# A change to a kernel

A Trainium2 kernel in raw Bass. Each change is traced through the code before it is run; then its result is given, and at the end why.

## The inputs

From the reference program:

~~~python
D_MODEL = 1024
BATCH = 1
SEQ = 256
DEPTH = 2
M_HEADS = 4
M_HEAD_DIM = 256
M_WIDTH = M_HEADS * M_HEAD_DIM
M_CHUNK = 128
CONV_WIDTH = 5
ATT_SLOTS = 8
ATT_HEAD_DIM = 64
ATT_PATTERNS = ((128, 1), (512, 4), (2048, 16))
N_PATTERNS = 3
ATT_HEADS = ATT_SLOTS * N_PATTERNS
ATT_WIDTH = ATT_HEADS * ATT_HEAD_DIM
ATT_OUT = ATT_SLOTS * ATT_HEAD_DIM
D_FF = -(-8 * D_MODEL // (3 * 256)) * 256
DN_ALPHA = (2 * DEPTH) ** 0.25
DN_BETA = (8 * DEPTH) ** -0.25
LN_EPS = 1e-5
NEG = -1e30
IN_SECTIONS = (2 * M_WIDTH, M_WIDTH, M_WIDTH, 4 * M_HEADS, 3 * ATT_WIDTH, 2 * D_MODEL)
N_IN = sum(IN_SECTIONS)
SSM_HEAD_DIM = 64
SSM_HEADS = D_MODEL // SSM_HEAD_DIM
SSM_WIDTH = SSM_HEADS * SSM_HEAD_DIM
SSM_GROUPS = 2
SSM_STATE = 128
SSM_CONV = 7
SSM_CHUNK = 128
ATTN_HEAD_DIM = 64
ATTN_HEADS = D_MODEL // ATTN_HEAD_DIM
ATTN_KV_HEADS = ATTN_HEADS // 4
ATTN_WIDTH = ATTN_HEADS * ATTN_HEAD_DIM
KV_WIDTH = ATTN_KV_HEADS * ATTN_HEAD_DIM
WINDOW = 128
ATTN_BLOCK = 128
def setup_inputs(seed=0):
    out = dict(first_inputs(seed))
    for name, value in second_inputs(seed + 1).items():
        if name != "x":
            out[name + "_2"] = value
    return out
def setup_inputs(seed=0):
    import zlib
    import numpy as np
    out = dict(_drawn_inputs(seed))
    spreads = {}
    factors = {'conv_w': 3.649,
     'conv_b': 64.0,
     'gn_w': 32.603,
     'b_ada': 3.549,
     'conv_b_2': 3.745,
     'attn_sink_2': 8.0,
     'ffn_conv_b_2': 8.0}
    for name, (base, spread) in spreads.items():
        noise = np.random.default_rng([zlib.crc32(name.encode()), seed]).standard_normal(out[name].shape)
        drawn = base * np.exp(spread * noise) if base else spread * noise
        out[name] = __import__('jax').numpy.asarray(drawn.astype(out[name].dtype))
    for name, factor in factors.items():
        out[name] = (out[name] * factor).astype(out[name].dtype)
    return out
~~~

## The kernel

This version passes the check below. Parts that the changes do not touch are left out, as marked.

~~~python
from contextlib import ExitStack
import math
import numpy as np
import concourse.bass as bass
from concourse import mybir
F32 = mybir.dt.float32
F32R = mybir.dt.float32r
ACT = mybir.ActivationFunctionType
ALU = mybir.AluOpType
AX = mybir.AxisListType.X
P = 128
T = 256
TT = T // P
D = 1024
# ... lines 15 to 17 left out
CHUNK = KT * PAIR
# ... lines 19 to 22 left out
MH, MD = 4, 256
# ... lines 24 to 35 left out
ABUF = 3
BANKS = 4
V_ADA, V_NEXT, V_CW = 0, 6 * KT, 8 * KT
# ... lines 39 to 88 left out
def first_block(nc, ctx, A, hT, k):
    def sb(name, shape, dtype=F32):
        return ctx.enter_context(nc.sbuf_tensor(name, shape, dtype))
    def sem(name):
        return ctx.enter_context(nc.semaphore(name))
    ones_d, ones_m, ones1, ident, eps, one = k["ones_d"], k["ones_m"], k["ones1"], k["ident"], k["eps"], k["one"]
    PB, MB = k["PB"], k["MB"]
# ... lines 96 to 120 left out
    def place(name, shape, at, dtype=F32):
        return nc.alloc_sbuf_tensor_at(name, shape, dtype, offset=area + at * KB)
# ... lines 123 to 143 left out
    W = place("W", [P, 3 * T], 76)
# ... lines 145 to 156 left out
    sel = place("sel", [MH, MH, P], 106)
# ... lines 158 to 177 left out
    s_small = sem("small_landed")
# ... lines 179 to 241 left out
        kind, i = step
# ... lines 243 to 256 left out
    def subtract(eng, step, half):
# ... lines 258 to 262 left out
    PIECES = [(0, 0, 0, T), (0, 1, P, T), (1, 0, 0, P), (1, 1, 0, T)]
    PLACE = [0, T, T + P, 2 * T]
    with nc.Fori(0, DEPTH) as layer:
        with nc.Block() as block:
# ... lines 267 to 287 left out
            def _(pe):
# ... lines 289 to 355 left out
                for step in PLAN1:
# ... lines 357 to 404 left out
                    elif kind == "ml_norm":
                        pe.wait_ge(s_mp, i + 1)
                        for d, order in ((0, (0, 1)), (1, (3, 2))):
                            for n, piece in enumerate(order):
                                _, _, t0, t1 = PIECES[piece]
# ... lines 410 to 467 left out
                    elif kind == "w2":
                        pe.wait_ge(s_hid, i + 1)
                        for kt in range(2):
                            hi, lo = split(step, kt)
                            for n in range(KT):
                                m = product(MB[n // 2][:, n % 2 * T:(n % 2 + 1) * T],
# ... lines 474 to 476 left out
                                            skip_group_check=True)
                            m.then_inc(s_used, 1)
            @block.scalar
            def _(act):
                steps = [0]
                def link(ins):
                    steps[0] += 1
                    ins.then_inc(s_act, 1)
                    act.wait_ge(s_act, steps[0])
# ... lines 486 to 499 left out
                for step in PLAN1:
# ... lines 501 to 568 left out
                    elif kind in ("o", "gbr"):
# ... lines 570 to 573 left out
                        act.activation(sth[n % 2][:], PB[b][:].rearrange("p (a t) -> p a t", a=2), ACT.Tanh,
                                       scale=0.5).then_inc(s_tho, 1)
# ... lines 576 to 621 left out
            def _(dve):
                steps = [0]
                def link(ins):
                    steps[0] += 1
                    ins.then_inc(s_dve, 1)
                    dve.wait_ge(s_dve, steps[0])
# ... lines 628 to 630 left out
                def modulate(step):
# ... lines 632 to 634 left out
                    at, to = (V_ADA, mod) if kind == "ada" else (V_NEXT, mod1)
# ... lines 636 to 640 left out
                    dve.tensor_tensor(to[:, 2 * i:2 * i + 2], dots[:], vec[:, at + 2 * i:at + 2 * i + 2],
                                      ALU.add).then_inc(s_ada, 1)
# ... lines 643 to 654 left out
                for step in PLAN1:
# ... lines 656 to 659 left out
                    if kind == "u":
# ... lines 661 to 668 left out
                        for n in range(2):
                            quad = slice(4 * n, 4 * n + 4)
                            dve.wait_ge(s_uh, 2 * i + n + 1)
                            dve.tensor_tensor(u_lo[:, quad, :], cen[:, quad, :], u_hi[:, quad, :].bitcast(F32),
                                              ALU.subtract).then_inc(s_u, 1)
                        dve.wait_ge(s_u, 2 * i + 2)
                        if i == 0:
                            for n in range(AHEAD):
                                rest_weights(n)
                            dve.wait_ge(s_small, 96)
                            dve.wait_ge(s_gw_hi, 1)
                            dve.tensor_tensor(wgate_lo[:], wgate[:], wgate_hi[:].bitcast(F32), ALU.subtract).then_inc(s_gw_lo, 1)
                        link(dve.tensor_scalar(hT[:], hT[:], ALPHA, None, ALU.mult))
                    elif kind == "gate":
                        dve.wait_ge(s_gt, 1)
                        dve.tensor_copy(gtok[:].rearrange("p a g -> p (a g)"), MB[0][:, 0:TT * 16]).then_inc(s_gtc, 1)
# ... lines 685 to 697 left out
                        dve.tensor_tensor(gsrc[:], gate[:, 0::2, :], fcum[:], ALU.subtract).then_inc(s_rows, 1)
# ... lines 699 to 703 left out
                        dve.tensor_tensor(rows[:, :, 1, :], rows[:, :, 0, :], fcum[:], ALU.subtract).then_inc(s_rows, 1)
                    elif kind == "qk":
# ... lines 706 to 710 left out
                        for half in range(2):
                            tile = 2 * i + half
                            dve.tensor_scalar(cacc[:, half, :], zc[:, i % 2, half, 0:T], conv_w(0, tile),
                                              vec[:, V_CB + tile:V_CB + tile + 1], ALU.mult, ALU.add).then_inc(s_dve, 1)
# ... lines 715 to 727 left out
                        scale = 0.5 * (MD ** -0.5 if i < 4 else 1.0)
# ... lines 729 to 731 left out
                        dve.tensor_scalar(qkT[:, 2 * i:2 * i + 2, :], cacc[:], scale, None, ALU.mult).then_inc(s_qk, 1)
# ... lines 733 to 746 left out
                    elif kind == "ml_norm":
# ... lines 748 to 754 left out
                        dve.tensor_tensor(W[:, PLACE[3] + P:PLACE[3] + T], W[:, PLACE[3] + P:PLACE[3] + T],
                                          W[:, PLACE[1]:PLACE[1] + P], ALU.add).then_inc(s_mw, 1)
# ... lines 757 to 771 left out
                    elif kind in ("o", "gbr"):
# ... lines 773 to 786 left out
                        if kind == "gbr" and i == 0:
                            dve.wait_ge(s_hh, 1)
                            dve.tensor_tensor(hm_lo[:], hm[:], hm_hi[:].bitcast(F32), ALU.subtract).then_inc(s_hn, 1)
                    elif kind == "att":
                        if i < 2 * SLOTS:
# ... lines 792 to 795 left out
                            if i >= ABUF:
                                dve.wait_ge(s_at, i - ABUF + 1)
# ... lines 798 to 812 left out
                        if n > 0 and n % 2:
# ... lines 814 to 816 left out
                            dve.tensor_tensor(lo, MB[3][:, j * P:(j + 1) * P].rearrange("p (a b) -> p a b", b=2),
                                              hi.bitcast(F32), ALU.subtract).then_inc(s_o, 1)
# ... lines 819 to 823 left out
                    elif kind == "wb":
# ... lines 825 to 831 left out
                        if i == 1:
                            for n in range(2):
                                quad = slice(4 * n, 4 * n + 4)
                                dve.wait_ge(s_mh, n + 1)
                                dve.tensor_tensor(mix_lo[:, quad, :], mix[:, quad, :], mix_hi[:, quad, :].bitcast(F32),
                                                  ALU.subtract).then_inc(s_ml, 1)
                    elif kind == "wo":
                        b = result(step)
                        for half in range(2):
                            kt = 2 * i + half
                            dve.scalar_tensor_tensor(out=hT[:, kt, :], in0=PB[b][:, half * T:(half + 1) * T],
                                                     scalar=mod[:, 2 * KT + kt:2 * KT + kt + 1], in1=hT[:, kt, :],
                                                     op0=ALU.mult, op1=ALU.add).then_inc(s_pre, 1)
                        dve.wait_ge(s_pre, 2 * i + 2)
                    elif kind == "ln":
                        if i == 1:
                            dve.wait_ge(s_used, 2 * len(MAIN1))
                            for kt in range(KT):
                                dve.scalar_tensor_tensor(out=hT[:, kt, :], in0=MB[kt // 2][:, kt % 2 * T:(kt % 2 + 1) * T],
                                                         scalar=mod[:, 5 * KT + kt:5 * KT + kt + 1], in1=hT[:, kt, :],
                                                         op0=ALU.mult, op1=ALU.add).then_inc(s_pre, 1)
                            dve.wait_ge(s_pre, 2 * KT)
                        dve.wait_ge(s_mean, i + 1)
                        for n in range(2):
                            part = slice(4 * n, 4 * n + 4)
                            mean = NB[i][0][:, 0:T].rearrange("p (o t) -> p o t", o=1).to_broadcast([P, 4, T])
                            dve.tensor_tensor(cen[:, part, :], hT[:, part, :], mean, ALU.subtract).then_inc(s_cen, 1)
# ... lines 859 to 867 left out
                    elif kind == "w3":
# ... lines 869 to 875 left out
                        dve.tensor_tensor(hid_lo[:, 2 * i:2 * i + 2, :], hf[:], hid_hi[:, 2 * i:2 * i + 2, :].bitcast(F32),
                                          ALU.subtract).then_inc(s_hid, 1)
# ... lines 878 to 895 left out
SH, SP, SG, SN = 16, 64, 2, 128
TAPS2, TAPS_FF = 7, 3
XBC = 12
AH, KV = 16, 4
WINDOW = 128
BUCKETS, MAX_DIST = 32, 128
# ... lines 902 to 936 left out
def second_block(nc, ctx, A, hT, k):
    def sb(name, shape, dtype=F32):
        return ctx.enter_context(nc.sbuf_tensor(name, shape, dtype))
    def sem(name):
        return ctx.enter_context(nc.semaphore(name))
    ones_d, ones_g, ident, eps, one = k["ones_d"], k["ones_m"], k["ident"], k["eps"], k["one"]
    PB, MB = k["PB"], k["MB"]
# ... lines 944 to 960 left out
    dtok = sb("dtok", [P, TT, 2 * SH])
    aexp = sb("aexp", [SH, 2])
    cols = sb("cols", [P, 2, TT, 2, SH])
    band = sb("band", [P, AH, 3 * P])
    mx = sb("mx2", [P, ABUF, 2])
    nmx = sb("nmx2", [P, ABUF, 2])
    es = sb("es", [P, ABUF, 2])
    den = sb("den2", [P, ABUF, 2])
    area = -(-nc.sbuf_base // 64) * 64
    ctx.enter_context(nc.sbuf_tensor("area2", [P, (80 * KB + 64) // 4], F32))
# ... lines 971 to 979 stand in the diff
    spl = place("spl", [SH, 2, T], 45)
    acum = place("acum", [SH, 2, T], 47)
    one16 = place("one16", [SH, T], 49)
    yT = place("yT", [P, KT, T], 50)
# ... lines 984 to 986 left out
    vA = place("vA2", [P, TT, KV * 64], 78)
    sq = place("sq2", [P, KT, T], 0)
    grs = place("grs", [P, SG, T], 8)
# ... lines 990 to 1001 left out
    with nc.Block() as block:
        @block.vector
        def _(dve):
# ... lines 1005 to 1007 left out
            dve.memset(ones_g[:], 1.0 * SG / D).then_inc(s_const, 1)
# ... lines 1009 to 1023 left out
    s_small = sem("small2_landed")
# ... lines 1025 to 1038 left out
    s_col = sem("decay_columns_ready")
    s_zc = sem("conv2_input_ready")
    s_cacc = sem("conv2_sum_ready")
    s_cth = sem("conv2_tanh_ready")
    s_xbc = sem("conv2_ready")
    s_cb = sem("cb_done")
    s_cbm = sem("cb_masked")
# ... lines 1046 to 1052 stand in the diff
    s_yT = sem("ssd_output_ready")
    s_zth = sem("z_tanh_ready")
    s_zs = sem("z_silu_ready")
    s_yg = sem("ssd_gated")
    s_ysq = sem("ssd_squares_ready")
# ... lines 1058 to 1078 left out
    PIECES = [(0, 0, 0, T), (0, 1, P, T), (1, 0, 0, P), (1, 1, 0, T)]
    PLACE = [0, T, T + P, 2 * T]
# ... lines 1081 to 1094 left out
    def subtract(eng, step, half):
        eng.wait_ge(s_hi, 2 * CHUNKS2.index(step) + half + 1)
        eng.tensor_tensor(part(w_lo, step, half), raw_half(step, half), part(w_hi, step, half).bitcast(F32),
                          ALU.subtract).then_inc(s_lo_pool if by_pool(step, half) else s_lo_dve, 1)
# ... lines 1099 to 1103 left out
        kind, i = step
# ... lines 1105 to 1110 left out
    with nc.Fori(0, DEPTH) as layer:
        with nc.Block() as block:
            @block.sync
            def _(sp):
                sp.dma_start(vec[:], A["vec2"][layer]).then_inc(s_small, 16)
# ... lines 1116 to 1122 stand in the diff
                        sp.wait_ge(s_lo_dve, by_dve)
                        if by_pool_:
                            sp.wait_ge(s_lo_pool, by_pool_)
                    sp.dma_start(raw[:, c % RING, :], A["stream2"][layer, c]).then_inc(s_landed[c % RING], 16)
                    if c == RING:
                        src = bass.AP(k["bias_rows"].tensor, 0, [[1, P], [2 * T, AH], [1, 3 * P]])
                        sp.dma_start(band[:], src).then_inc(s_bandd, 16)
            @block.tensor
            def _(pe):
# ... lines 1132 to 1195 left out
                for step in PLAN2:
# ... lines 1197 to 1246 left out
                    elif kind == "x_turn":
                        pe.wait_ge(s_xbc, 6)
                        if i == 1:
                            pe.wait_ge(s_col, 1)
                        if i >= 2:
                            pe.wait_ge(s_xtok, i - 1)
                        tt, t0 = i // 2, i % 2 * 4
                        for b in range(4):
                            m = pe.transpose(MB[2 + i % 2][:, b * P:(b + 1) * P], xbc[:, t0 + b, tt * P:(tt + 1) * P], ident[:])
                        m.then_inc(s_xt, 1)
                    elif kind == "ssd":
                        if i < SH:
                            if i == 0:
# ... lines 1260 to 1276 stand in the diff
                        for g in range(SG):
                            for n in range(4):
                                m = pe.matmul(PB[0][:, g * T:(g + 1) * T], ones_g[:], sq[:, 4 * g + n, :],
                                              start=n == 0, stop=n == 3)
                        m.then_inc(s_yvar, 1)
                    elif kind == "att2":
                        if i == 0:
                            pe.wait_ge(s_yT, SH // 2)
                        if i < SH:
# ... lines 1286 to 1288 left out
                        if TURN <= i < SH + TURN:
# ... lines 1290 to 1303 left out
            def _(act):
                steps = [0]
                def link(ins):
                    steps[0] += 1
                    ins.then_inc(s_act, 1)
                    act.wait_ge(s_act, steps[0])
# ... lines 1310 to 1312 left out
                def round_weights(n):
# ... lines 1314 to 1316 left out
                    for half in range(2):
                        if n >= SPLIT:
                            act.wait_ge(s_used, 2 * (n - SPLIT) + half + 1)
                        act.activation(part(w_hi, CHUNKS2[n], half), raw_half(CHUNKS2[n], half), ACT.Copy).then_inc(s_hi, 1)
                def halves(ap):
                    return ap.rearrange("p (a t) -> p a t", a=2)
                for step in PLAN2:
# ... lines 1324 to 1327 left out
                    if kind == "rms":
# ... lines 1329 to 1333 left out
                        link(act.activation(lnv[:], MB[0][:, 0:T], ACT.Ln, bias=eps[:, 0:1]))
                        act.activation(rstd[:], lnv[:], ACT.Exp, scale=-0.5).then_inc(s_rstd, 1)
                        for n in range(2):
                            act.wait_ge(s_uf, 2 * i + n + 1)
                            act.activation(u_hi[:, 4 * n:4 * n + 4, :], uf[:, 4 * n:4 * n + 4, :], ACT.Copy)\
                               .then_inc(s_uh, 1)
# ... lines 1340 to 1346 stand in the diff
                        link(act.activation(aexp[:], dvec[:, 2:4], ACT.Exp))
                        link(act.activation(spl[:], dtr[:], ACT.Abs))
                        link(act.activation(spl[:], spl[:], ACT.Exp, scale=-1.0))
                        act.activation(spl[:], spl[:], ACT.Ln, bias=one[0:SH, :]).then_inc(s_sp, 1)
                    elif kind == "xbc":
# ... lines 1352 to 1354 left out
                        act.activation(zc[:, n % 2, :, pad:pad + T], halves(PB[b][:]), ACT.Copy).then_inc(s_zc, 1)
                        act.wait_ge(s_cacc, n + 1)
                        act.activation(cth[:], cacc[:], ACT.Tanh, scale=0.5).then_inc(s_cth, 1)
                    elif kind == "ak2":
                        b = result(step)
                        for half in range(2):
                            for lo in (0, 64):
                                ins = act.activation(kT[lo:lo + 64, half::2, :], halves(PB[b][64 * half:64 * half + 64, :]),
                                                     ACT.Copy)
                        ins.then_inc(s_k, 1)
                    elif kind == "av2":
                        b = result(step)
                        act.activation(vA[:], halves(PB[b][:]), ACT.Copy).then_inc(s_v, 1)
                    elif kind == "aq2":
                        b = result(step)
                        dst = qT[:, 2 * i:2 * i + 2, :].rearrange("p a (j t) -> p (a j) t", t=P)[:, :, ::-1]
                        act.activation(dst, PB[b][:].rearrange("p (a t) -> p a t", t=P), ACT.Copy, scale=0.125)\
                           .then_inc(s_q, 1)
                    elif kind == "z":
                        b = result(step)
# ... lines 1375 to 1388 stand in the diff
                    elif kind == "ssd_norm":
                        act.wait_ge(s_yvar, 1)
                        link(act.activation(grs[:], halves(PB[0][:]), ACT.Ln, bias=eps[:, 0:1]))
                        act.activation(grs[:], grs[:], ACT.Exp, scale=-0.5).then_inc(s_yrs, 1)
                        for n in range(2):
                            act.wait_ge(s_yf, n + 1)
                            act.activation(y_hi[:, 4 * n:4 * n + 4, :], yT[:, 4 * n:4 * n + 4, :], ACT.Copy)\
                               .then_inc(s_yh, 1)
                    elif kind == "att2":
                        b = i % ABUF
                        if TURN <= i < SH + TURN:
# ... lines 1400 to 1403 left out
                            act.activation(PT[:].rearrange("p a b -> p (a b)"), MB[2][:], ACT.Copy).then_inc(s_pt, 1)
                        n = i - VALUES
                        if n > 0 and n % 2:
                            kv, j, _ = unit(n)
                            act.wait_ge(s_av, n + 1)
                            act.activation(o_hi[:, 2 * kv:2 * kv + 2, j * P:(j + 1) * P][:, :, ::-1],
                                           halves(MB[3][:, 0:2 * P]), ACT.Copy).then_inc(s_oh, 1)
                        if i < SH:
                            act.wait_ge(s_am, i + 1)
                            act.activation(es[:, b, :], es[:, b, :], ACT.Exp)
                            for odd in range(2):
                                ins = act.activation(S[:, b, odd, :], S[:, b, odd, :], ACT.Exp,
                                                     bias=nmx[:, b, odd:odd + 1], accum_out=den[:, b, odd:odd + 1])
                            ins.then_inc(s_ae, 1)
                    elif kind == "wg":
# ... lines 1419 to 1421 left out
                        act.activation(zf[:, i % 2, :, padf:padf + T], halves(PB[b][:]), ACT.Copy).then_inc(s_zf, 1)
                    elif kind == "wu":
# ... lines 1424 to 1426 left out
                        act.activation(hid_hi[:, 2 * i:2 * i + 2, :], hf[:], ACT.Copy).then_inc(s_hidh, 1)
            @block.vector
            def _(dve):
                steps = [0]
                def link(ins):
                    steps[0] += 1
                    ins.then_inc(s_dve, 1)
                    dve.wait_ge(s_dve, steps[0])
                def halves(ap):
                    return ap.rearrange("p (a t) -> p a t", a=2)
                def convolve(out, x, weight, bias, tile, taps, tiles):
                    for half in range(2):
                        dve.tensor_scalar(out[:, half, :], x[:, half, 0:T], column(weight + tile + half),
                                          column(bias + tile + half), ALU.mult, ALU.add).then_inc(s_dve, 1)
                        steps[0] += 1
                    for tap in range(1, taps):
                        for half in range(2):
                            dve.wait_ge(s_dve, steps[0] - 1)
                            ins = dve.scalar_tensor_tensor(
                                out=out[:, half, :], in0=x[:, half, tap:tap + T],
                                scalar=column(weight + tap * tiles + tile + half), in1=out[:, half, :],
                                op0=ALU.mult, op1=ALU.add)
# ... lines 1449 to 1452 left out
                    return ins
                def rest_weights(n):
                    if n < len(CHUNKS2):
                        for half in range(2):
# ... lines 1457 to 1463 stand in the diff
                        for n in due(CHUNKS2, step):
                            rest_weights(n)
                    if kind == "rms":
                        dve.wait_ge(s_rstd, i + 1)
# ... lines 1468 to 1473 left out
                        for n in range(2):
                            quad = slice(4 * n, 4 * n + 4)
                            dve.wait_ge(s_uh, 2 * i + n + 1)
                            dve.tensor_tensor(u_lo[:, quad, :], uf[:, quad, :], u_hi[:, quad, :].bitcast(F32),
                                              ALU.subtract).then_inc(s_u, 1)
                        dve.wait_ge(s_u, 2 * i + 2)
                        if i == 0:
# ... lines 1481 to 1483 left out
                            dve.tensor_tensor(wdt_lo[:], wdt[:], wdt_hi[:].bitcast(F32), ALU.subtract).then_inc(s_dw_lo, 1)
                    elif kind == "dt":
                        dve.wait_ge(s_dt, 1)
                        dve.tensor_copy(dtok[:].rearrange("p a g -> p (a g)"), MB[1][:, 0:TT * 2 * SH]).then_inc(s_dtc, 1)
                        dve.wait_ge(s_dtt, 1)
                        for d in range(2):
                            ins = dve.tensor_scalar(dtr[:, d, :], MB[2][0:SH, d * T:(d + 1) * T], dvec[:, d:d + 1], None, ALU.add)
# ... lines 1491 to 1493 left out
                        link(dve.scalar_tensor_tensor(out=dtr[:], in0=dtr[:], scalar=0.0, in1=spl[:], op0=ALU.max, op1=ALU.add))
                        for d in range(2):
                            ins = dve.tensor_scalar(spl[:, d, :], dtr[:, d, :], aexp[:, d:d + 1], -1.0, ALU.mult, ALU.mult)
                        link(ins)
                        for d, way in ((0, slice(None)), (1, slice(None, None, -1))):
                            ins = dve.tensor_tensor_scan(acum[:, d, way], one16[:], spl[:, d, way], 0.0, ALU.mult, ALU.add)
# ... lines 1500 to 1506 stand in the diff
                        convolve(cacc, zc[:, n % 2], V2_CW, V2_CB, 2 * i, TAPS2, XBC).then_inc(s_cacc, 1)
                        dve.wait_ge(s_cacc, n + 1)
                        dve.wait_ge(s_cth, n + 1)
                        link(dve.scalar_tensor_tensor(out=cacc[:], in0=cth[:], scalar=1.0, in1=cacc[:],
                                                      op0=ALU.add, op1=ALU.mult))
                        dve.tensor_scalar(xbc[:, 2 * i:2 * i + 2, :], cacc[:], 0.5, None, ALU.mult).then_inc(s_xbc, 1)
                        dve.wait_ge(s_xbc, n + 1)
                    elif kind == "cb":
                        dve.wait_ge(s_cb, 1)
                        for g in range(SG):
                            for (d, s, t0, t1), at in zip(PIECES, PLACE):
                                ins = dve.tensor_tensor(cbm[:, g, at:at + t1 - t0], MB[g][:, s * T + t0:s * T + t1],
                                                        tri[:, at:at + t1 - t0], ALU.mult)
                        ins.then_inc(s_cbm, 1)
                        dve.wait_ge(s_cbm, 1)
                        dve.wait_ge(s_col, 1)
                    elif kind == "z":
                        dve.wait_ge(s_zth, i + 1)
# ... lines 1525 to 1552 stand in the diff
                            dve.scalar_tensor_tensor(out=yT[:, pair, :], in0=xbc[:, pair, :], scalar=column(V2_D + pair),
                                                     in1=MB[2 + pair % 2][:, 0:T], op0=ALU.mult, op1=ALU.add).then_inc(s_yT, 1)
                    elif kind == "ssd_gate":
                        dve.wait_ge(s_yT, KT)
                        dve.wait_ge(s_zs, 4)
# ... lines 1558 to 1560 left out
                    elif kind == "ssd_norm":
# ... lines 1562 to 1568 left out
                        for n in range(2):
                            quad = slice(4 * n, 4 * n + 4)
                            dve.wait_ge(s_yh, n + 1)
                            dve.tensor_tensor(y_lo[:, quad, :], yT[:, quad, :], y_hi[:, quad, :].bitcast(F32),
                                              ALU.subtract).then_inc(s_yn, 1)
                    elif kind == "att2":
                        if i < SH:
# ... lines 1576 to 1580 left out
                            if i >= ABUF:
                                dve.wait_ge(s_at, i - ABUF + 1)
# ... lines 1583 to 1588 left out
                            dve.tensor_tensor(es[:, b, :], sink, mx[:, b, :], ALU.subtract).then_inc(s_am, 1)
# ... lines 1590 to 1598 left out
                        if n > 0 and n % 2:
# ... lines 1600 to 1602 left out
                            dve.tensor_tensor(lo, halves(MB[3][:, 0:2 * P]), hi.bitcast(F32), ALU.subtract).then_inc(s_o, 1)
# ... lines 1604 to 1612 left out
                    elif kind == "wu":
# ... lines 1614 to 1621 left out
                        dve.tensor_tensor(hid_lo[:, 2 * i:2 * i + 2, :], hf[:], hid_hi[:, 2 * i:2 * i + 2, :].bitcast(F32),
                                          ALU.subtract).then_inc(s_hid, 1)
# ... lines 1624 to 1637 left out
def epilogue(nc, A, hT, k):
    with ExitStack() as own:
        def sb(name, shape):
            return own.enter_context(nc.sbuf_tensor(name, shape, F32))
        def sem(name):
            return own.enter_context(nc.semaphore(name))
        sq, lnv, rstd, w = sb("f_sq", [P, KT, T]), sb("f_lnv", [P, T]), sb("f_rstd", [P, T]), sb("f_w", [P, KT])
        s_w, s_sq, s_var, s_ln, s_rstd, s_y, s_out = (
            sem(n) for n in ("final_weight_landed", "final_squares_ready", "final_mean_done", "final_log_ready",
                             "final_rstd_ready", "final_ready", "output_stored"))
        with nc.Block() as block:
            @block.sync
            def _(sp):
                sp.dma_start(w[:], A["final"]).then_inc(s_w, 16)
                for n in range(2):
                    sp.wait_ge(s_y, 4 * n + 4)
                    sp.dma_start(A["out"][:, 4 * n:4 * n + 4, :], sq[:, 4 * n:4 * n + 4, :]).then_inc(s_out, 16)
                sp.wait_ge(s_out, 32)
# ... lines 1656 to 1663 left out
            def _(act):
# ... lines 1665 to 1667 left out
                act.activation(lnv[:], k["PB"][0][:, 0:T], ACT.Ln, bias=k["eps"][:, 0:1]).then_inc(s_ln, 1)
                act.wait_ge(s_ln, 1)
                act.activation(rstd[:], lnv[:], ACT.Exp, scale=-0.5).then_inc(s_rstd, 1)
            @block.vector
            def _(dve):
                dve.wait_ge(s_w, 16)
                dve.wait_ge(s_rstd, 1)
                for kt in range(KT):
                    dve.scalar_tensor_tensor(out=sq[:, kt, :], in0=hT[:, kt, :], scalar=w[:, kt:kt + 1], in1=rstd[:],
                                             op0=ALU.mult, op1=ALU.mult).then_inc(s_y, 1)
def prologue(nc, ctx, A, hT, k):
    with ExitStack() as own:
# ... lines 1680 to 1682 left out
        def sem(name):
            sems.append(own.enter_context(nc.semaphore(name)))
            return sems[-1]
        x, cen, sq = sb("x", [P, KT, T]), sb("x_cen", [P, KT, T]), sb("x_sq", [P, KT, T])
        c, lnv, rstd = sb("c", [P, D]), sb("x_lnv", [P, T]), sb("x_rstd", [P, T])
        w, bias = sb("w_mod", [P, KT, CHUNK]), sb("b_mod", [P, 2 * KT])
# ... lines 1689 to 1693 left out
        s_w = [sem(f"x_weights_landed{i}") for i in range(KT)]
        s_mod = sem("x_modulation_done")
        onehot, rel, bias_row = sb("onehot", [BUCKETS + 1, 2 * T]), sb("rel", [BUCKETS + 1, AH]), sb("bias_row", [AH, 2 * T])
        s_row, s_rowc, s_rowd = sem("bias_row_projected"), sem("bias_row_copied"), sem("bias_row_stored")
        psum = k["PB"]
        with nc.Block() as block:
            @block.sync
            def _(sp):
                sp.dma_start(x[:], A["xT"]).then_inc(s_in, 16)
                sp.dma_start(c[:], A["c"].to_broadcast([P, D])).then_inc(s_in, 16)
                sp.dma_start(k["ident"][:], A["ident"]).then_inc(s_in, 16)
                sp.dma_start(bias[:], A["vec1"][0, :, V_ADA:V_ADA + 2 * KT]).then_inc(s_in, 16)
                sp.dma_start(onehot[:], A["onehot"]).then_inc(s_in, 16)
                sp.dma_start(rel[0:BUCKETS, :], A["rel"]).then_inc(s_in, 16)
                for i in range(KT):
                    sp.dma_start(w[:, i, :], A["first_ada"][i]).then_inc(s_w[i], 16)
                sp.wait_ge(s_rowc, 1)
                sp.dma_start(k["bias_rows"], bias_row[:]).then_inc(s_rowd, 16)
                sp.wait_ge(s_rowd, 16)
            @block.tensor
            def _(pe):
# ... lines 1715 to 1723 left out
                pe.matmul(psum[2][0:AH, :], rel[:], onehot[:], start=True, stop=True).then_inc(s_row, 1)
            @block.scalar
            def _(act):
# ... lines 1727 to 1732 left out
                act.activation(lnv[:], psum[1][:, 0:T], ACT.Ln, bias=k["eps"][:, 0:1]).then_inc(s_ln, 1)
                act.wait_ge(s_ln, 1)
                act.activation(rstd[:], lnv[:], ACT.Exp, scale=-0.5).then_inc(s_rstd, 1)
            @block.vector
            def _(dve):
                dve.memset(k["ones_d"][:], 1.0 / D).then_inc(s_const, 1)
# ... lines 1739 to 1742 left out
                dve.memset(rel[BUCKETS:BUCKETS + 1, :], 1.0).then_inc(s_const, 1)
                dve.wait_ge(s_mean, 1)
                mean = psum[0][:, 0:T].rearrange("p (o t) -> p o t", o=1).to_broadcast([P, KT, T])
                dve.tensor_tensor(cen[:], x[:], mean, ALU.subtract).then_inc(s_cen, 1)
# ... lines 1747 to 1754 left out
                for i in range(KT):
                    dve.wait_ge(s_w[i], 16)
# ... lines 1757 to 1768 left out
def build(nc, A, parts=2):
    with ExitStack() as ctx:
# ... lines 1771 to 1773 left out
             "ident": sb("ident", [P, P]), "eps": sb("eps", [P, 1]), "one": sb("one", [P, 1])}
        hT = sb("hT", [P, KT, T])
        k["PB"] = [ctx.enter_context(nc.psum_tensor(f"projected{i}", [P, 2 * T], F32)) for i in range(BANKS)]
        k["MB"] = [ctx.enter_context(nc.psum_tensor(f"mixed{i}", [P, 2 * T], F32)) for i in range(4)]
# ... lines 1778 to 1788 left out
        s_out = ctx.enter_context(nc.semaphore("output_stored"))
        with nc.Block() as block:
            @block.sync
            def _(sp):
                sp.dma_start(A["out"], hT[:]).then_inc(s_out, 16)
                sp.wait_ge(s_out, 16)
def columns(w, width=PAIR):
    layers, r, cols = w.shape
    w = w.reshape(layers, r // P, P, cols // width, width // P, P).transpose(0, 3, 2, 4, 1, 5)
    return w.reshape(layers, cols // width, P, r // P * width)
def rows_of(w, tiles=2):
    layers, r, cols = w.shape
# ... lines 1801 to 1808 left out
    return np.where(np.concatenate(pieces, axis=1), 0.0, NEG).astype(np.float32)
# ... lines 1810 to 1818 left out
    return np.concatenate(out, axis=1).astype(np.float32)
def triangle_table():
    return (mask_table() == 0.0).astype(np.float32)
def bucket_table():
    rel = np.arange(-T + 1, T + 1)
    half, exact = BUCKETS // 2, BUCKETS // 4
    n = np.abs(rel)
    far = exact + (np.log(np.maximum(n, 1).astype(np.float32) / exact) / np.float32(math.log(MAX_DIST / exact))
                   * (half - exact)).astype(np.int32)
    bucket = np.where(rel > 0, half, 0) + np.where(n < exact, n, np.minimum(far, half - 1))
    table = np.zeros((BUCKETS + 1, 2 * T), np.float32)
    table[bucket, np.arange(2 * T)] = n <= WINDOW
    table[BUCKETS] = np.where(n <= WINDOW, 0.0, NEG)
    return table
def layout(inputs):
    a = {n: np.asarray(v) for n, v in inputs.items()}
    w = a["w_in"]
    cut = np.cumsum([0, D, D, D, D, 16, 1536, 1536, 1536, 2 * D])
    part = {n: w[:, :, cut[m]:cut[m + 1]] for m, n in enumerate(("q", "k", "v", "o", "gate", "aq", "ak", "av", "gbr"))}
    ada = a["w_ada"].transpose(0, 2, 1).reshape(DEPTH, 3 * KT, 2, P, D).transpose(0, 1, 3, 2, 4)
    chunks = {"ada": ada.reshape(DEPTH, 3 * KT, P, CHUNK), "qk": columns(w[:, :, 0:2 * D]), "v": columns(part["v"]),
              "aq": columns(part["aq"]), "ak": columns(part["ak"]), "av": columns(part["av"]),
              "o": columns(part["o"]), "gbr": columns(part["gbr"]), "wa": columns(a["w_a"]),
              "wb": columns(a["w_b"], 512), "wo": columns(a["w_out"]), "w1": columns(a["w1"]),
              "w3": columns(a["w3"]), "w2": rows_of(a["w2"])}
    chunks["ada_next"] = np.roll(chunks["ada"][:, :KT], -1, axis=0)
# ... lines 1845 to 1852 stand in the diff
               "wo2": rows_of(a["w_out_2"]), "wg": columns(up[:, :, 0:FF]), "wu": columns(up[:, :, FF:2 * FF]),
               "wd": rows_of(a["w_down_2"])}
    vec2 = [tiled(a[n]) for n in ("norm1_w_2", "conv_w_2", "conv_b_2")]
    vec2 += [tiled(np.repeat(a["d_skip_2"], SP, axis=1))]
    vec2 += [tiled(a[n]) for n in ("ssm_norm_w_2", "norm2_w_2", "ffn_conv_w_2", "ffn_conv_b_2")]
    vec2 += [np.broadcast_to(a["attn_sink_2"][:, None, :], (DEPTH, P, AH))]
    out = {
        "stream2": in_order(chunks2, CHUNKS2),
# ... lines 1861 to 1867 stand in the diff
        "ident": np.eye(P, dtype=np.float32),
        "mask": mask_table(), "dist": distance_table(), "sel": sel,
        "first_ada": chunks["ada"][0, :KT],
        "stream1": in_order(chunks, CHUNKS1),
        "vec1": np.concatenate([tiled(v) for v in vec], axis=2),
# ... lines 1873 to 1875 left out
    return {n: np.ascontiguousarray(v) for n, v in out.items()}
def kernel(**inputs):
# ... lines 1878 to 1880 left out
    arrays, A = {}, {}
    for name, a in layout(inputs).items():
        arrays[f"in_{name}_dram"] = a
        A[name] = nc.dram_tensor(f"in_{name}_dram", a.shape, mybir.dt.from_np(a.dtype), kind="ExternalInput").ap()
    A["out"] = nc.dram_tensor("out_dram", (P, KT, T), F32, kind="ExternalOutput").ap()
# ... lines 1886 to 1888 left out
~~~

## The check

Each version is built for the chip and then run in the instruction-level simulator with its race detector on. The run must end, and the outputs must be finite and agree with the reference within bounds. A version can fail by a data race, a semaphore race, a deadlock, NaN or inf, wrong values, a read of memory that it has not written, or a refusal by the build. The simulator fills memory that was never written with NaN and refuses most reads of bytes that still belong to an earlier tile.

## Change 1, to the kernel above

~~~diff
--- before.py
+++ after.py
@@ -971,9 +971,8 @@
     def place(name, shape, at, dtype=F32):
         return nc.alloc_sbuf_tensor_at(name, shape, dtype, offset=area + at * KB)
     xbc = place("xbc", [P, XBC, T], 0)
-    xtok = place("xtok", [P, TT, D], 12)
+    xtok = [place("xtok_fwd", [P, TT, D], 12), place("xtok_bwd", [P, TT, D], 26)]
     cbm = place("cbm", [P, SG, 3 * T], 20)
-    sel = place("sel2", [SH, SH, P], 26)
     tri = place("tri", [P, 3 * T], 34)
     W = place("W2", [P, ABUF, 3 * T], 37)
     dtr = place("dtr", [SH, 2, T], 43)
@@ -1046,7 +1045,6 @@
     s_xt = sem("x_turned")
     s_xtok = sem("x_tokens_ready")
     s_bc = sem("decay_spread")
-    s_ex = sem("decay_exponents_ready")
     s_ee = sem("decay_exps_ready")
     s_w = sem("ssd_weights_ready")
     s_y = sem("ssd_values_done")
@@ -1116,7 +1114,6 @@
                 sp.dma_start(wdt[:], A["wdt"][layer]).then_inc(s_small, 16)
                 sp.dma_start(dvec[:], A["dvec"][layer]).then_inc(s_small, 16)
                 sp.dma_start(tri[:], A["tri"]).then_inc(s_small, 16)
-                sp.dma_start(sel[:], A["sel2"]).then_inc(s_small, 16)
                 for c in range(len(CHUNKS2)):
                     if c >= RING:
                         by_dve, by_pool_ = rests(CHUNKS2[c - RING], 1)
@@ -1260,17 +1257,20 @@
                                 pe.wait_ge(s_cbm, 1)
                                 pe.wait_ge(s_xtok, 4)
                             if i >= 2:
-                                pe.wait_ge(s_ex, i - 1)
-                            pe.matmul(MB[i % 2][:], sel[:, i, :], acum[:, :, :], start=True, stop=True).then_inc(s_bc, 1)
+                                pe.wait_ge(s_ee, i - 1)
+                            row = ident[0:SH, i:i + 1].to_broadcast([SH, P])
+                            pe.matmul(MB[i % 2][:], row, acum[:, :, :], start=True, stop=True).then_inc(s_bc, 1)
                         if i >= VALUES:
                             h = i - VALUES
                             pe.wait_ge(s_w, h + 1)
                             if h % 2 == 0 and h >= 4:
                                 pe.wait_ge(s_yT, h // 2 - 1)
-                            for s, at in ((0, PLACE[0]), (1, PLACE[3])):
-                                m = pe.matmul(MB[2 + h // 2 % 2][64 * (h % 2):64 * (h % 2) + 64, 0:T],
-                                              xtok[:, s, h * SP:(h + 1) * SP], W[:, h % ABUF, at:at + T],
-                                              start=s == 0, stop=s == 1)
+                            for n, piece in enumerate((0, 1, 2, 3)):
+                                d, s, t0, t1 = PIECES[piece]
+                                at = PLACE[piece]
+                                m = pe.matmul(MB[2 + h // 2 % 2][64 * (h % 2):64 * (h % 2) + 64, t0:t1],
+                                              xtok[d][:, s, h * SP:(h + 1) * SP], W[:, h % ABUF, at:at + t1 - t0],
+                                              start=n == 0, stop=n == 3, skip_group_check=True)
                             m.then_inc(s_y, 1)
                     elif kind == "ssd_norm":
                         pe.wait_ge(s_ysq, 1)
@@ -1340,7 +1340,7 @@
                         if i == 0:
                             for n in range(AHEAD):
                                 round_weights(n)
-                            act.wait_ge(s_small, 80)
+                            act.wait_ge(s_small, 64)
                             act.activation(wdt_hi[:], wdt[:], ACT.Copy).then_inc(s_dw_hi, 1)
                     elif kind == "dt":
                         act.wait_ge(s_dtb, 1)
@@ -1375,14 +1375,17 @@
                         if i >= 2:
                             act.wait_ge(s_zs, i - 1)
                         act.activation(sth[i % 2][:], halves(PB[b][:]), ACT.Tanh, scale=0.5).then_inc(s_zth, 1)
-                    elif kind == "x_turn":
-                        act.wait_ge(s_xt, i + 1)
-                        act.activation(xtok[:, i // 2, i % 2 * 512:i % 2 * 512 + 512], MB[2 + i % 2][:], ACT.Copy)\
-                           .then_inc(s_xtok, 1)
                     elif kind == "ssd":
                         if i < SH:
-                            act.wait_ge(s_ex, i + 1)
-                            act.activation(W[:, i % ABUF, :], W[:, i % ABUF, :], ACT.Exp).then_inc(s_ee, 1)
+                            act.wait_ge(s_bc, i + 1)
+                            if i == 0:
+                                act.wait_ge(s_col, 1)
+                            if i >= ABUF:
+                                act.wait_ge(s_y, i - ABUF + 1)
+                            for (d, s, t0, t1), at in zip(PIECES, PLACE):
+                                ins = act.activation(W[:, i % ABUF, at:at + t1 - t0], MB[i % 2][:, d * T + t0:d * T + t1],
+                                                     ACT.Exp, bias=cols[:, 0, s, d, i:i + 1])
+                            ins.then_inc(s_ee, 1)
                     elif kind == "ssd_gate":
                         act.wait_ge(s_yg, 1)
                         act.activation(sq[:], yT[:], ACT.Square).then_inc(s_ysq, 1)
@@ -1457,7 +1460,7 @@
                             if not by_pool(CHUNKS2[n], half):
                                 subtract(dve, CHUNKS2[n], half)
                 link(dve.memset(one16[:], 1.0))
-                dve.wait_ge(s_small, 80)
+                dve.wait_ge(s_small, 64)
                 for step in PLAN2:
                     kind, i = step
                     if step in CHUNKS2:
@@ -1500,7 +1503,9 @@
                         ins.then_inc(s_ac, 1)
                     elif kind == "dt_columns":
                         dve.wait_ge(s_colt, 1)
-                        dve.tensor_copy(cols[:].rearrange("p a b c d -> p (a b c d)"), MB[3][:, 0:8 * SH]).then_inc(s_col, 1)
+                        flat = cols[:].rearrange("p a b c d -> p (a b c d)")
+                        dve.tensor_scalar(flat[:, 0:4 * SH], MB[3][:, 0:4 * SH], -1.0, None, ALU.mult)
+                        dve.tensor_copy(flat[:, 4 * SH:8 * SH], MB[3][:, 4 * SH:8 * SH]).then_inc(s_col, 1)
                     elif kind == "xbc":
                         n = XBC_ORDER.index(i)
                         dve.wait_ge(s_zc, n + 1)
@@ -1525,28 +1530,21 @@
                         b = turn(step)
                         dve.scalar_tensor_tensor(out=zs[:, 2 * i:2 * i + 2, :], in0=sth[i % 2][:], scalar=1.0,
                                                  in1=halves(PB[b][:]), op0=ALU.add, op1=ALU.mult).then_inc(s_zs, 1)
+                    elif kind == "x_turn":
+                        dve.wait_ge(s_xt, i + 1)
+                        for d in range(2):
+                            to = xtok[d][:, i // 2, i % 2 * 512:i % 2 * 512 + 512].rearrange("p (h c) -> p h c", c=SP)
+                            dt = cols[:, 1, i // 2, d, i % 2 * 8:i % 2 * 8 + 8].rearrange("p (h o) -> p h o", o=1)
+                            ins = dve.tensor_tensor(to, MB[2 + i % 2][:].rearrange("p (h c) -> p h c", c=SP),
+                                                    dt.to_broadcast([P, 8, SP]), ALU.mult)
+                        ins.then_inc(s_xtok, 1)
                     elif kind == "ssd":
-                        if i < SH:
-                            dve.wait_ge(s_bc, i + 1)
-                            if i >= ABUF:
-                                dve.wait_ge(s_y, i - ABUF + 1)
-                            for (d, s, t0, t1), at in zip(PIECES, PLACE):
-                                ins = dve.tensor_scalar(W[:, i % ABUF, at:at + t1 - t0], MB[i % 2][:, d * T + t0:d * T + t1],
-                                                        cols[:, 0, s, d, i:i + 1], 0.0, ALU.subtract, ALU.min)
-                            ins.then_inc(s_ex, 1)
                         if 1 <= i <= SH:
                             h = i - 1
-                            g = h // (SH // SG)
                             dve.wait_ge(s_ee, h + 1)
-                            for (d, s, t0, t1), at in zip(PIECES, PLACE):
-                                w = W[:, h % ABUF, at:at + t1 - t0]
-                                ins = dve.scalar_tensor_tensor(out=w, in0=w, scalar=cols[:, 1, s, d, h:h + 1],
-                                                               in1=cbm[:, g, at:at + t1 - t0], op0=ALU.mult, op1=ALU.mult)
-                            link(ins)
                             w = W[:, h % ABUF, :]
-                            dve.tensor_tensor(w[:, 0:P], w[:, 0:P], w[:, PLACE[2]:PLACE[2] + P], ALU.add)
-                            dve.tensor_tensor(w[:, PLACE[3] + P:PLACE[3] + T], w[:, PLACE[3] + P:PLACE[3] + T],
-                                              w[:, PLACE[1]:PLACE[1] + P], ALU.add).then_inc(s_w, 1)
+                            dve.scalar_tensor_tensor(out=w, in0=w, scalar=1.0, in1=cbm[:, h // (SH // SG), :],
+                                                     op0=ALU.min, op1=ALU.mult).then_inc(s_w, 1)
                         if i > VALUES and i % 2 == 0:
                             pair = (i - 4) // 2
                             dve.wait_ge(s_y, 2 * pair + 2)
@@ -1845,8 +1843,6 @@
     vec = [a["b_ada"], np.roll(a["b_ada"][:, :2 * D], -1, axis=0), a["conv_w"], a["conv_b"], a["gn_w"], a["ln1_g"], a["ln1_b"], a["ln2_g"], a["ln2_b"]]
     sel = np.zeros((MH, MH, P), np.float32)
     sel[np.arange(MH), np.arange(MH)] = 1.0
-    sel2 = np.zeros((SH, SH, P), np.float32)
-    sel2[np.arange(SH), np.arange(SH)] = 1.0
     w2, up = a["w_in_2"], a["w_up_2"]
     chunks2 = {"z": columns(w2[:, :, 0:1024]), "xbc": columns(w2[:, :, 1024:2560]), "aq2": columns(w2[:, :, 2592:3616]),
                "ak2": columns(w2[:, :, 3616:3872]), "av2": columns(w2[:, :, 3872:4128]),
@@ -1861,7 +1857,7 @@
         "vec2": np.concatenate(vec2, axis=2),
         "wdt": w2[:, :, 2560:2592].reshape(DEPTH, KT, P, 32).transpose(0, 2, 1, 3),
         "dvec": np.concatenate([a["dt_bias_2"].transpose(0, 2, 1), a["a_log_2"].transpose(0, 2, 1)], axis=2),
-        "onehot": bucket_table(), "tri": triangle_table(), "sel2": sel2, "rel": a["rel_bias_2"],
+        "onehot": bucket_table(), "tri": triangle_table(), "rel": a["rel_bias_2"],
         "final": tiled(a["final_norm_w_2"][None])[0],
         "xT": a["x"][0].T.reshape(KT, P, T).transpose(1, 0, 2),
         "c": a["c"],
~~~

### Trace

1. Hunks in order.
- `xtok` becomes a pair at 12 KB and 26 KB; `sel2` is dropped.
- `s_ex` is dropped, and so is the `sel` DMA.
- PE spreads a row through a broadcast `ident` column into `MB[i % 2]`, waiting on `s_ee`. The values matmuls become four pieces into `MB[2]`/`MB[3]`.
- `s_small` waits go from 80 to 64 on ACT and DVE.
- ACT loses `x_turn` and takes the decay exponent from PSUM into `W`, biased by `cols`.
- DVE negates half of `cols`, takes `x_turn` with a dt multiply, and shortens `ssd` to one min/mult.
- The host loses `sel2`.

2. Space. Each `xtok` takes 2*1024*4 = 8192 bytes: 12..20 and 26..34 KB. `cbm` takes 2*768*4 = 6 KB, 20..26; `tri` takes 34..37. The old `sel2` held 16*128*4 = 8 KB at 26, so the footprint is unchanged. The new tenant lives longer, until the last values matmul. Printed overlays `sq2` (0..8) and `grs` (8..10) miss it; lines 984 to 986 and 990 to 1001 are left out.

3. `W2` takes 3*768*4 = 9 KB, 37..46. Slot 2 is 43..46, which covers `dtr` (43..45) and the start of `spl` (45..47). ACT now writes that slot at i=2 instead of DVE. Could it hit bytes still being read? ACT waited `s_col` 1 at i=0. DVE raises `s_col` after `s_colt`, the column transposes being done. The scans that read `spl` precede that on DVE, through `s_ac`. `acum` at 47..49 and `one16` at 49 lie outside. Ordered.

4. Small DMAs. They were vec, wdt, dvec, tri and sel, 5*16 = 80. Four remain, giving 64. Both printed waits use the full total, so no partial count is accepted.

5. Row spread. `ident[0:SH, i:i+1].to_broadcast([SH, P])` is a [16,128] fp32 SBUF operand with free step 0, a readable pattern. The product is acum[i, t] on all 128 partitions over 512 columns, one bank. `ident` and `acum` both use partitions 0..15. `ident` was loaded in the prologue and already serves the transposes.

6. Bank reuse for the spread. At i=0, `s_cbm` 1 shows DVE finished reading MB[0] and MB[1]. At i=2 PE waits `s_ee` 1, ACT's last read of MB[0]; at i=15 it waits 14, head 13 in MB[1]. ACT reads head i only after `s_bc` i+1. No two engines share a bank.

7. `W` slots. ACT at i=3 waits `s_y` 1, so head 0's PE reads of slot 0 are done; at i=15 it waits 13, head 12, slot 0. DVE rewrites the slot after `s_ee` h+1 and PE reads after `s_w` h+1. Each ACT exp group has four writes with the increment on the last; ScalarE's queue is strict FIFO by the Trainium skill's PSUM page, and together the four cover 0..767.

8. Is there a cycle? PE spread i needs `s_ee` i-1, that is head i-2, which needs `s_y` i-4. DVE pair 0 is at i=4 and waits `s_y` 2, heads 0 and 1, whose `s_w` came at DVE i=1 and 2. VALUES is unprinted, but that pair formula fits 2 or 3. For 2, PE issues head 1 at step 3; for 3, at step 4, after spread 4 needing `s_ee` 3. ACT head 2 needs no `s_y`. Both advance.

9. Values matmul. Pieces in order: (d0,s0) columns 0..255 at W 0; (d0,s1) columns 128..255 at 256; (d1,s0) columns 0..127 at 384; (d1,s1) columns 0..255 at 512. `start` falls on the first, which covers all 256 columns, so every later write accumulates. The Trainium skill's PSUM page says a first matmul clears bits for the bank times the written quadrants. Even heads write partitions 0..63 and odd heads 64..127, so the other head's bits survive. Head 4 waits `s_yT` 1 before reusing MB[2]; head 14 waits 6, pair 5, also MB[3]. This replaces the two removed adds.

10. `cols`. Its shape [P,2,2,2,16] makes each kind 64 wide, and 4*SH = 64 splits it exactly. The first half becomes -acum, so the bias gives acum[t]-acum[s]. The second half keeps dt. All 128 columns are written, both from PSUM by VectorE into SBUF, which is legal. The increment sits on the second instruction; ACT waits `s_col`.

11. `x_turn` on DVE. Turn 0 covers tiles 0..3 of token tile 0, heads 0..7; the slice is `cols[:, 1, 0, d, 0:8]`. Turn 3 covers token tile 1, heads 8..15. Both destinations are filled before `s_xtok` reaches 4, which PE awaits at `ssd` 0. Turn 2 reuses MB[2] after `s_xtok` 1, raised after both d reads. Input one is PSUM, the other SBUF.

12. Could turn 0 read `cols` before the same engine's write lands? Turn 1 is covered by PE's `s_col` wait. For turn 0, PLAN2 is left out, but PE requires `s_xbc` 6, and DVE's xbc steps wait on their own increments. The `cb` step also waits `s_col` 1. If columns precede either, as the printed gating suggests, it is closed; the exact order cannot be shown.

13. Values. Formerly exp(min(x,0))*dt*cbm; now min(exp(x),1)*cbm with dt in `xtok[d]`. These are equal. `cbm[:, g, :]` is 768 wide, matching `w`, and already masked by `tri`.

14. Can exp overflow? The clamp now follows the exp. In masked positions, t before s for d=0, x is positive, up to 127 steps of dt*A. Above about 88 the exp is inf. `ALU.min` with 1.0 turns it to 1 before the multiply by cbm's 0, so no 0*inf product forms. The inf would stay inside `W`; whether it occurs depends on unprinted drawn values. The stated output check is not touched.

15. Weighing. Ordering, banks, slots and arithmetic all close on printed lines. The riskiest new access is ACT writing `W` over `dtr`, closed by `act.wait_ge(s_col, 1)`. The residual doubts are a transient inf in `W`, the plan order, and hidden overlays at 26..34 KB. The forecast is a pass, with a transient inf as the leading alternative.

Verdict before the run: it passes the check (chance of passing: 73 in 100).

### Result

The version produced NaN or inf.

~~~text
NonfiniteError: dt.float32@mixed1_set:[[512, 128], [1, 256]]_acted has 4270 nonfinite elements, 13.031005859375%
~~~

## Trying a fix

Step 14 found it. `mixed1` is `MB[1]`, hence an odd head; [1, 256] fits piece 0 (d=0) likely, or piece 3. The 4270 are 13.03% of 128*256, below that piece's 8128 masked positions. The check refuses the exp's overflow itself, before `ALU.min`.

~~~diff
--- before.py
+++ after.py
@@ -1385,6 +1385,7 @@
                             for (d, s, t0, t1), at in zip(PIECES, PLACE):
                                 ins = act.activation(W[:, i % ABUF, at:at + t1 - t0], MB[i % 2][:, d * T + t0:d * T + t1],
-                                                     ACT.Exp, bias=cols[:, 0, s, d, i:i + 1])
-                            ins.then_inc(s_ee, 1)
+                                                     ACT.Relu, bias=cols[:, 0, s, d, i:i + 1], scale=-1.0)
+                            link(ins)
+                            act.activation(W[:, i % ABUF, :], W[:, i % ABUF, :], ACT.Exp, scale=-1.0).then_inc(s_ee, 1)
                     elif kind == "ssd_gate":
                         act.wait_ge(s_yg, 1)
@@ -1504,7 +1505,5 @@
                     elif kind == "dt_columns":
                         dve.wait_ge(s_colt, 1)
-                        flat = cols[:].rearrange("p a b c d -> p (a b c d)")
-                        dve.tensor_scalar(flat[:, 0:4 * SH], MB[3][:, 0:4 * SH], -1.0, None, ALU.mult)
-                        dve.tensor_copy(flat[:, 4 * SH:8 * SH], MB[3][:, 4 * SH:8 * SH]).then_inc(s_col, 1)
+                        dve.tensor_copy(cols[:].rearrange("p a b c d -> p (a b c d)"), MB[3][:, 0:8 * SH]).then_inc(s_col, 1)
                     elif kind == "xbc":
                         n = XBC_ORDER.index(i)
~~~

Relu gives max(acum[s] - acum[t], 0), so the negated Exp stays within 0 and 1; `cols` must hold +acum for that, hence the plain copy. `link` orders the four writes before the in-place Exp, and `s_ee` still follows every read of `MB`. No space or new semaphore is needed. The remaining risks are the extra `s_act` counts beside left-out lines, the plan order behind the `cols` reads in `x_turn`, and a hidden overlay on `xtok_bwd`. A pass is likely. Chance of passing: 86 in 100.

The patched version passed the check.

The pass confirms that bounding the exponent before `ACT.Exp` removes the nonfinite result, and the program itself changes; the patched version was not run on a chip. It gives up the negated `cols`, which `scale=-1.0` requires, and the exponential straight out of PSUM: `ACT.Relu` now reads `MB`, and a second activation rewrites `W`. The clamp `scalar=1.0` with `op0=ALU.min` is now redundant and could go. "likely, or piece 3" leaves the piece open, and the run does not settle it.

## Why change 1 failed

The decisive rule comes from the check, as the message shows it: a nonfinite activation result fails, even on the way to the output. Before the change `0.0, ALU.subtract, ALU.min` bounded every exponent, masked positions included, ahead of `ACT.Exp`. The change clamped only after it.

On a chip, not run, inf would meet min with 1.0 and then the zero of `cbm`, giving 0 by ordinary fp32 arithmetic. The Trainium skill's ScalarE page says that exp overflows far positive. On that arithmetic only the checker objects.

The trace in hindsight. Step 14 found the mechanism and discarded it: "The inf would stay inside `W`" and "The stated output check is not touched." It assumed that only outputs are examined, though the check lists "NaN or inf" among the failures without limiting it to outputs.

It also left the size of the exponent aside as unprinted. The drawn values are indeed not shown, but the removed clamp ahead of `ACT.Exp` guarded against positive exponents, and 127 steps need average only about 0.7 each to pass 88.7. That made overflow a main risk, short of certain.

Step 13's "These are equal" holds for the product after the min but not for the intermediate, which overflows in one order only. Step 15 named this first among its residual doubts and as "the leading alternative", yet still forecast a pass. The patched version moved neither the four-piece values matmul, the `xtok` pair nor the row spread through `ident`, and it passed.

To carry over. When a clamp moves from before an exp to after it, bound the largest exponent over all lanes, masked ones included, and test that intermediate against a check that rejects inf on the way, even if the later min and mask give the right product.
